# Start-up tensor-engine filler, DMA cost model, and issuing queue of mixer C's DRAM round trip

A Trainium2 kernel in Tile, reviewed for correctness before it was run.

## The reference

~~~python
import math
import jax, jax.numpy as jnp
from jax import lax
import numpy as np
D_MODEL = 1024
BATCH = 1
SEQ = 128
DEPTH = 2
DEC_BATCH = 1
DEC_SEQ = 256
PAST_LEN = 128
GRID_W = 64
Q_BLOCK = 128
ROPE_BASE = 10000.0
EPS = 1e-6
A_HEADS = 4
A_KV_HEADS = 2
A_HEAD_DIM = 64
B_HEADS = 4
B_KEY_DIM = 32
B_VAL_DIM = 64
B_GATE_RANK = 16
B_GATE_NORM = 16.0
B_CHUNK = 64
C_HEADS = 4
C_HEAD_DIM = 32
D_HEADS = 4
D_NOPE_DIM = 64
D_ROPE_DIM = 32
D_V_DIM = 64
D_Q_RANK = 192
D_KV_RANK = 128
N_BRANCH = 4
BRANCH_WIDTH = 256
D_FF = 2816
CONV_W = 3
IN_SPLITS = (
    ('a_q', A_HEADS * A_HEAD_DIM), ('a_k', A_KV_HEADS * A_HEAD_DIM), ('a_v', A_KV_HEADS * A_HEAD_DIM),
    ('b_q', B_HEADS * B_KEY_DIM), ('b_k', B_HEADS * B_KEY_DIM), ('b_v', B_HEADS * B_VAL_DIM),
    ('b_r', B_HEADS * B_VAL_DIM), ('b_gf', B_GATE_RANK), ('b_gb', B_GATE_RANK),
    ('c_q', C_HEADS * 2 * C_HEAD_DIM), ('c_k', C_HEADS * 2 * C_HEAD_DIM), ('c_v', C_HEADS * 2 * C_HEAD_DIM),
    ('d_q', D_Q_RANK), ('d_kv', D_KV_RANK), ('d_kr', D_ROPE_DIM),
    ('gates', N_BRANCH * D_MODEL),
)
kernel_name = 'hybrid_diffusion_prefix_trunk_step'
def split_cols(z):
    out = {}
    off = 0
    for name, w in IN_SPLITS:
        out[name] = z[..., off:off + w]
        off += w
    return out
def rmsnorm(x, g):
    xf = x.astype(jnp.float32)
    y = xf * lax.rsqrt(jnp.mean(xf * xf, axis=-1, keepdims=True) + EPS)
    return (y * g.astype(jnp.float32)).astype(x.dtype)
def grid_positions(n):
    rows = n // GRID_W
    t = jnp.arange(rows * GRID_W)
    return (t // GRID_W).astype(jnp.float32), (t % GRID_W).astype(jnp.float32)
def rope_1d(x, pos):
    half = x.shape[-1] // 2
    inv = ROPE_BASE ** (-jnp.arange(half, dtype=jnp.float32) / half)
    ang = pos[:, None] * inv[None, :]
    shape = (1, pos.shape[0]) + (1,) * (x.ndim - 3) + (half,)
    cos = jnp.cos(ang).reshape(shape)
    sin = jnp.sin(ang).reshape(shape)
    xf = x.astype(jnp.float32)
    x1, x2 = xf[..., :half], xf[..., half:]
    return jnp.concatenate([x1 * cos - x2 * sin, x2 * cos + x1 * sin], axis=-1).astype(x.dtype)
def rope_2d(x, row, col):
    r = x.shape[-1] // 2
    return jnp.concatenate([rope_1d(x[..., :r], row), rope_1d(x[..., r:], col)], axis=-1)
def sweep_q_blocks(fn, qs):
    b, sq = qs[0].shape[:2]
    nb = sq // Q_BLOCK
    blocks = tuple(jnp.moveaxis(q.reshape((b, nb, Q_BLOCK) + q.shape[2:]), 1, 0) for q in qs)
    out = jnp.moveaxis(lax.map(fn, blocks), 0, 1)
    return out.reshape((b, sq) + out.shape[3:])
def gqa_attention(q, k, v, scale):
    def block(qb):
        (qb,) = qb
        s = jnp.einsum('bqhgd,bkhd->bhgqk', qb, k).astype(jnp.float32) * scale
        p = jax.nn.softmax(s, axis=-1).astype(v.dtype)
        return jnp.einsum('bhgqk,bkhd->bqhgd', p, v)
    return sweep_q_blocks(block, (q,))
def diff_attention(q, k, v, lam, scale):
    def block(qb):
        (qb,) = qb
        s = jnp.einsum('bqhjd,bkhjd->bhjqk', qb, k).astype(jnp.float32) * scale
        p = jax.nn.softmax(s, axis=-1)
        a = (p[:, :, 0] - lam * p[:, :, 1]).astype(v.dtype)
        return jnp.einsum('bhqk,bkhe->bqhe', a, v)
    return sweep_q_blocks(block, (q,))
def gla_scan(q, k, v, logg, s0):
    f32 = jnp.float32
    bsz, n, h, dk = q.shape
    dv = v.shape[-1]
    nc = n // B_CHUNK
    ch = lambda t: t.reshape((bsz, nc, B_CHUNK) + t.shape[2:]).astype(f32)
    qc, kc, vc = ch(q), ch(k), ch(v)
    bc = jnp.cumsum(ch(logg), axis=2)
    b_last = bc[:, :, -1]
    causal = jnp.tril(jnp.ones((B_CHUNK, B_CHUNK), bool))[None, None, :, :, None, None]
    expo = bc[:, :, :, None] - bc[:, :, None, :]
    decay = jnp.exp(jnp.where(causal, expo, -jnp.inf))
    attn = jnp.einsum('bcthd,bcshd,bctshd->bchts', qc, kc, decay)
    o_intra = jnp.einsum('bchts,bcshe->bcthe', attn, vc)
    q_dec = qc * jnp.exp(bc)
    k_dec = kc * jnp.exp(b_last[:, :, None] - bc)
    ds = jnp.einsum('bcshd,bcshe->bchde', k_dec, vc)
    g_last = jnp.exp(b_last)
    def step(s, inp):
        g, d = inp
        return g[..., None] * s + d, s
    s_fin, s_in = lax.scan(step, s0.astype(f32), (jnp.moveaxis(g_last, 1, 0), jnp.moveaxis(ds, 1, 0)))
    s_in = jnp.moveaxis(s_in, 0, 1)
    o_inter = jnp.einsum('bcthd,bchde->bcthe', q_dec, s_in)
    o = (o_intra + o_inter).reshape(bsz, n, h, dv)
    return o.astype(v.dtype), s_fin
def gla_bidir(q, k, v, lg_f, lg_b, s0_f, s0_b):
    o_f, s_f = gla_scan(q, k, v, lg_f, s0_f)
    flip = lambda t: jnp.flip(t, axis=1)
    o_b, s_b = gla_scan(flip(q), flip(k), flip(v), flip(lg_b), s0_b)
    return o_f + flip(o_b), s_f, s_b
def mixing_block(h, p, lam_init, pos, ctx):
    f32 = jnp.float32
    bsz, n, _ = h.shape
    z = split_cols(h @ p['w_in'])
    aq = rmsnorm(z['a_q'].reshape(bsz, n, A_KV_HEADS, A_HEADS // A_KV_HEADS, A_HEAD_DIM), p['a_qnorm_g'])
    ak = rmsnorm(z['a_k'].reshape(bsz, n, A_KV_HEADS, A_HEAD_DIM), p['a_knorm_g'])
    av = z['a_v'].reshape(bsz, n, A_KV_HEADS, A_HEAD_DIM)
    bq = z['b_q'].reshape(bsz, n, B_HEADS, B_KEY_DIM) * (B_KEY_DIM ** -0.5)
    bk = z['b_k'].reshape(bsz, n, B_HEADS, B_KEY_DIM)
    bv = z['b_v'].reshape(bsz, n, B_HEADS, B_VAL_DIM)
    lg_f = (jax.nn.log_sigmoid((z['b_gf'] @ p['b_gate_w_fwd'] + p['b_gate_b_fwd']).astype(f32)) / B_GATE_NORM).reshape(bsz, n, B_HEADS, B_KEY_DIM)
    lg_b = (jax.nn.log_sigmoid((z['b_gb'] @ p['b_gate_w_bwd'] + p['b_gate_b_bwd']).astype(f32)) / B_GATE_NORM).reshape(bsz, n, B_HEADS, B_KEY_DIM)
    cq = z['c_q'].reshape(bsz, n, C_HEADS, 2, C_HEAD_DIM)
    ck = z['c_k'].reshape(bsz, n, C_HEADS, 2, C_HEAD_DIM)
    cv = z['c_v'].reshape(bsz, n, C_HEADS, 2 * C_HEAD_DIM)
    dq = (rmsnorm(z['d_q'], p['d_qnorm_g']) @ p['d_w_uq']).reshape(bsz, n, D_HEADS, D_NOPE_DIM + D_ROPE_DIM)
    dckv = rmsnorm(z['d_kv'], p['d_kvnorm_g'])
    dkr = z['d_kr']
    if pos is not None:
        row, col = pos
        aq = rope_2d(aq, row, col)
        ak = rope_2d(ak, row, col)
        cq = rope_2d(cq, row, col)
        ck = rope_2d(ck, row, col)
        dq = jnp.concatenate([dq[..., :D_NOPE_DIM], rope_2d(dq[..., D_NOPE_DIM:], row, col)], axis=-1)
        dkr = rope_2d(dkr, row, col)
    if ctx is None:
        ak_all, av_all, ck_all, cv_all, ckv_all, kr_all = ak, av, ck, cv, dckv, dkr
        s0_f = jnp.zeros((bsz, B_HEADS, B_KEY_DIM, B_VAL_DIM), f32)
        s0_b = s0_f
    else:
        c_ak, c_av, s0_f, s0_b, c_ck, c_cv, c_ckv, c_kr = ctx
        cat = lambda a, b: jnp.concatenate([a.astype(b.dtype), b], axis=1)
        ak_all, av_all = cat(c_ak, ak), cat(c_av, av)
        ck_all, cv_all = cat(c_ck, ck), cat(c_cv, cv)
        ckv_all, kr_all = cat(c_ckv, dckv), cat(c_kr, dkr)
    oa = gqa_attention(aq, ak_all, av_all, A_HEAD_DIM ** -0.5).reshape(bsz, n, BRANCH_WIDTH)
    ob_raw, s_f, s_b = gla_bidir(bq, bk, bv, lg_f, lg_b, s0_f, s0_b)
    ob = (rmsnorm(ob_raw, p['b_onorm_g']) * jax.nn.silu(z['b_r'].reshape(bsz, n, B_HEADS, B_VAL_DIM))).reshape(bsz, n, BRANCH_WIDTH)
    lam = (jnp.exp(jnp.sum(p['c_lq1'].astype(f32) * p['c_lk1'].astype(f32)))
           - jnp.exp(jnp.sum(p['c_lq2'].astype(f32) * p['c_lk2'].astype(f32))) + lam_init)
    oc_raw = diff_attention(cq, ck_all, cv_all, lam, C_HEAD_DIM ** -0.5)
    oc = (rmsnorm(oc_raw, p['c_onorm_g']) * (1.0 - lam_init)).reshape(bsz, n, BRANCH_WIDTH)
    kv_up = (ckv_all @ p['d_w_ukv']).reshape(bsz, -1, D_HEADS, D_NOPE_DIM + D_V_DIM)
    sk = kv_up.shape[1]
    dk_full = jnp.concatenate([kv_up[..., :D_NOPE_DIM],
                               jnp.broadcast_to(kr_all[:, :, None].astype(kv_up.dtype), (bsz, sk, D_HEADS, D_ROPE_DIM))], axis=-1)
    dv_all = kv_up[..., D_NOPE_DIM:]
    od = gqa_attention(dq[:, :, :, None], dk_full, dv_all, (D_NOPE_DIM + D_ROPE_DIM) ** -0.5).reshape(bsz, n, BRANCH_WIDTH)
    branches = jnp.stack([oa, ob, oc, od], axis=2)
    proj = jnp.einsum('bnjw,jwd->bnjd', branches, p['w_branch'])
    gates = jax.nn.sigmoid(z['gates'].reshape(bsz, n, N_BRANCH, D_MODEL).astype(f32)).astype(proj.dtype)
    out = jnp.sum(gates * proj, axis=2) @ p['w_out']
    return out, (ak, av, s_f, s_b, ck, cv, dckv, dkr)
def conv_ffn(h, p):
    u = h @ p['w_ffu']
    g = h @ p['w_ffg']
    up = jnp.pad(u, ((0, 0), (1, 1), (0, 0)))
    w = p['conv_w']
    u = up[:, :-2] * w[0] + up[:, 1:-1] * w[1] + up[:, 2:] * w[2] + p['conv_b']
    return (jax.nn.gelu(u) * g) @ p['w_ffd']
def trunk_layer(x, cvec, p, lam_init, pos, ctx):
    mod = jax.nn.silu(cvec) @ p['w_mod'] + p['b_mod']
    sh1, sc1, g1, sh2, sc2, g2 = jnp.split(mod[:, None, :], 6, axis=-1)
    h = rmsnorm(x, p['norm1_g']) * (1.0 + sc1) + sh1
    mix, cache = mixing_block(h, p, lam_init, pos, ctx)
    x = x + g1 * mix
    h = rmsnorm(x, p['norm2_g']) * (1.0 + sc2) + sh2
    x = x + g2 * conv_ffn(h, p)
    return x, cache
def setup_inputs(seed: int = 0) -> dict:
    key = jax.random.key(seed)
    keys = jax.random.split(key, 64)
    cnt = [0]
    def nrm(shape, scale=1.0):
        k = keys[cnt[0]]
        cnt[0] += 1
        return jax.random.normal(k, shape, jnp.float32) * scale
    def gain(shape):
        return 1.0 + nrm(shape, 0.02)
    in_width = sum(w for _, w in IN_SPLITS)
    L = DEPTH
    return {
        'x_prompt': nrm((BATCH, SEQ, D_MODEL)),
        'x_sample': nrm((DEC_BATCH, DEC_SEQ, D_MODEL)),
        'c': nrm((DEC_BATCH, D_MODEL)),
        'cache_a_k': nrm((DEC_BATCH, L, PAST_LEN, A_KV_HEADS, A_HEAD_DIM)),
        'cache_a_v': nrm((DEC_BATCH, L, PAST_LEN, A_KV_HEADS, A_HEAD_DIM)),
        'state_b_fwd': nrm((DEC_BATCH, L, B_HEADS, B_KEY_DIM, B_VAL_DIM), 0.5),
        'state_b_bwd': nrm((DEC_BATCH, L, B_HEADS, B_KEY_DIM, B_VAL_DIM), 0.5),
        'cache_c_k': nrm((DEC_BATCH, L, PAST_LEN, C_HEADS, 2, C_HEAD_DIM)),
        'cache_c_v': nrm((DEC_BATCH, L, PAST_LEN, C_HEADS, 2 * C_HEAD_DIM)),
        'cache_d_ckv': nrm((DEC_BATCH, L, PAST_LEN, D_KV_RANK)),
        'cache_d_krope': nrm((DEC_BATCH, L, PAST_LEN, D_ROPE_DIM)),
        'c_ctx': nrm((D_MODEL,)),
        'w_mod': nrm((L, D_MODEL, 6 * D_MODEL), 0.5 * D_MODEL ** -0.5),
        'b_mod': nrm((L, 6 * D_MODEL), 0.02),
        'norm1_g': gain((L, D_MODEL)),
        'norm2_g': gain((L, D_MODEL)),
        'w_in': nrm((L, D_MODEL, in_width), D_MODEL ** -0.5),
        'a_qnorm_g': gain((L, A_HEAD_DIM)),
        'a_knorm_g': gain((L, A_HEAD_DIM)),
        'b_gate_w_fwd': nrm((L, B_GATE_RANK, B_HEADS * B_KEY_DIM), B_GATE_RANK ** -0.5),
        'b_gate_b_fwd': nrm((L, B_HEADS * B_KEY_DIM), 0.1),
        'b_gate_w_bwd': nrm((L, B_GATE_RANK, B_HEADS * B_KEY_DIM), B_GATE_RANK ** -0.5),
        'b_gate_b_bwd': nrm((L, B_HEADS * B_KEY_DIM), 0.1),
        'b_onorm_g': gain((L, B_VAL_DIM)),
        'c_lq1': nrm((L, C_HEAD_DIM), 0.1),
        'c_lk1': nrm((L, C_HEAD_DIM), 0.1),
        'c_lq2': nrm((L, C_HEAD_DIM), 0.1),
        'c_lk2': nrm((L, C_HEAD_DIM), 0.1),
        'c_onorm_g': gain((L, 2 * C_HEAD_DIM)),
        'd_qnorm_g': gain((L, D_Q_RANK)),
        'd_w_uq': nrm((L, D_Q_RANK, D_HEADS * (D_NOPE_DIM + D_ROPE_DIM)), D_Q_RANK ** -0.5),
        'd_kvnorm_g': gain((L, D_KV_RANK)),
        'd_w_ukv': nrm((L, D_KV_RANK, D_HEADS * (D_NOPE_DIM + D_V_DIM)), D_KV_RANK ** -0.5),
        'w_branch': nrm((L, N_BRANCH, BRANCH_WIDTH, D_MODEL), BRANCH_WIDTH ** -0.5),
        'w_out': nrm((L, D_MODEL, D_MODEL), D_MODEL ** -0.5),
        'w_ffu': nrm((L, D_MODEL, D_FF), D_MODEL ** -0.5),
        'w_ffg': nrm((L, D_MODEL, D_FF), D_MODEL ** -0.5),
        'conv_w': nrm((L, CONV_W, D_FF), CONV_W ** -0.5),
        'conv_b': nrm((L, D_FF), 0.02),
        'w_ffd': nrm((L, D_FF, D_MODEL), D_FF ** -0.5),
        'final_g': gain((D_MODEL,)),
    }
def reference(x_prompt, x_sample, c, cache_a_k, cache_a_v, state_b_fwd, state_b_bwd, cache_c_k, cache_c_v,
              cache_d_ckv, cache_d_krope, c_ctx, w_mod, b_mod, norm1_g, norm2_g, w_in, a_qnorm_g, a_knorm_g,
              b_gate_w_fwd, b_gate_b_fwd, b_gate_w_bwd, b_gate_b_bwd, b_onorm_g, c_lq1, c_lk1, c_lq2, c_lk2,
              c_onorm_g, d_qnorm_g, d_w_uq, d_kvnorm_g, d_w_ukv, w_branch, w_out, w_ffu, w_ffg, conv_w, conv_b,
              w_ffd, final_g):
    pos = grid_positions(x_sample.shape[1])
    xp, xs = x_prompt, x_sample
    ctx_vec = c_ctx[None, :]
    caches = []
    for l in range(DEPTH):
        p = {
            'w_mod': w_mod[l], 'b_mod': b_mod[l], 'norm1_g': norm1_g[l], 'norm2_g': norm2_g[l],
            'w_in': w_in[l], 'a_qnorm_g': a_qnorm_g[l], 'a_knorm_g': a_knorm_g[l],
            'b_gate_w_fwd': b_gate_w_fwd[l], 'b_gate_b_fwd': b_gate_b_fwd[l],
            'b_gate_w_bwd': b_gate_w_bwd[l], 'b_gate_b_bwd': b_gate_b_bwd[l], 'b_onorm_g': b_onorm_g[l],
            'c_lq1': c_lq1[l], 'c_lk1': c_lk1[l], 'c_lq2': c_lq2[l], 'c_lk2': c_lk2[l], 'c_onorm_g': c_onorm_g[l],
            'd_qnorm_g': d_qnorm_g[l], 'd_w_uq': d_w_uq[l], 'd_kvnorm_g': d_kvnorm_g[l], 'd_w_ukv': d_w_ukv[l],
            'w_branch': w_branch[l], 'w_out': w_out[l], 'w_ffu': w_ffu[l], 'w_ffg': w_ffg[l],
            'conv_w': conv_w[l], 'conv_b': conv_b[l], 'w_ffd': w_ffd[l],
        }
        lam_init = 0.8 - 0.6 * math.exp(-0.3 * l)
        xp, cache_l = trunk_layer(xp, ctx_vec, p, lam_init, None, None)
        caches.append(cache_l)
        ctx_l = (cache_a_k[:, l], cache_a_v[:, l], state_b_fwd[:, l], state_b_bwd[:, l],
                 cache_c_k[:, l], cache_c_v[:, l], cache_d_ckv[:, l], cache_d_krope[:, l])
        xs, _ = trunk_layer(xs, c, p, lam_init, pos, ctx_l)
    y_prompt = rmsnorm(xp, final_g)
    y_sample = rmsnorm(xs, final_g)
    stack = lambda i: jnp.stack([cl[i] for cl in caches], axis=1)
    new_a_k = stack(0)
    new_a_v = stack(1)
    new_b_fwd = stack(2)
    new_b_bwd = stack(3)
    new_c_k = stack(4)
    new_c_v = stack(5)
    new_d_ckv = stack(6)
    new_d_krope = stack(7)
    return (y_prompt, y_sample, new_a_k, new_a_v, new_b_fwd, new_b_bwd, new_c_k, new_c_v, new_d_ckv, new_d_krope)
_drawn_inputs = setup_inputs
def setup_inputs(seed=0):
    import zlib
    import numpy as np
    out = dict(_drawn_inputs(seed))
    spreads = {}
    factors = {'cache_a_k': 5.836,
     'cache_a_v': 4.765,
     'state_b_fwd': 8.0,
     'state_b_bwd': 8.0,
     'cache_d_ckv': 4.856,
     'cache_d_krope': 8.0,
     'norm2_g': 5.965,
     'a_qnorm_g': 8.0,
     'a_knorm_g': 8.547,
     'b_onorm_g': 8.0,
     'c_lq1': 8.0,
     'c_lk1': 8.0,
     'c_lq2': 3.078,
     'c_lk2': 3.757,
     'c_onorm_g': 8.0,
     'd_qnorm_g': 8.0,
     'd_kvnorm_g': 2.667,
     'conv_b': 8.0}
    for name, (base, spread) in spreads.items():
        noise = np.random.default_rng([zlib.crc32(name.encode()), seed]).standard_normal(out[name].shape)
        drawn = base * np.exp(spread * noise) if base else spread * noise
        out[name] = __import__('jax').numpy.asarray(drawn.astype(out[name].dtype))
    for name, factor in factors.items():
        out[name] = (out[name] * factor).astype(out[name].dtype)
    return out
~~~

## The kernel before

This version passed the check below.

Parts that the change does not touch are left out, as marked.

~~~python
import math
from collections import Counter
import numpy as np
import concourse.bass as bass
from concourse import mybir
from concourse._compat import with_exitstack
F32 = mybir.dt.float32
F32R = mybir.dt.float32r
I32 = mybir.dt.int32
U8 = mybir.dt.uint8
AF = mybir.ActivationFunctionType
ALU = mybir.AluOpType
AX = mybir.AxisListType
PSUM = bass.MemoryType.PSUM
L = 2
NT = 384
EPS = 1e-6
NF = 22
FD = (8, 7, 7)
SEG = ((0, 128), (128, 384))
CS0 = dict(ident=(0, 128), ones=(128, 128), sel=(256, 2), cvec=(258, 16))
NCS0 = 274
CST = dict(trif=(0, 128), trib=(128, 128), bd=(256, 256), cos_a=(512, 128), sin_a=(640, 128), cos_c=(768, 64),
           sin_c=(832, 64), eye2=(896, 32), hm=(928, 4), one2=(932, 33))
NCST = 965
VEC = dict(n1=(0, 8), n2=(8, 8), bmod=(16, 96), cw=(112, 66), cb=(178, 22), fg=(200, 8))
NVEC = 208
GAN = dict(ga=(0, 128), gb=(128, 64), gc=(192, 64), gdq=(256, 192), gdk=(448, 128), lqk=(576, 128), avc=(704, 128))
NGAN = 832
PKD = dict(uq0=(0, 384), uq1=(384, 384), ukv=(768, 512))
PKE = dict(sf=(0, 256), sb=(256, 256), gw=(512, 256))
NPKD, NPKE = 1280, 768
NMSK = 128 + 5 * 32
FK = 3
NU = NT + 2
UW = 448
NE = 13
NW = 16
NMR = 8
OPT = (1, 0, 0, 3, 0)
PR = dict(conv=3, mod=6, fin=0, norm=5, D=2, A=1, B=6, C=4, sq=4, un=5, fc=4)
Q = 1.0
LATS = (210.0, 130.0, 210.0)
MN = 4, 6
MS = (0, 5), (1, 0), (1, 1), (1, 2), (1, 3), (1, 4), (1, 5)
MG = ((0, 2), (0, 3), (0, 4)), MS[:MN[0]], MS[MN[0]:MN[1]], MS[MN[1]:]
TICK = 3413.0
WIN, THIN = 4500.0, 0.3
RC = (0.6127977038364543, -2.043313830363309, 1.8766171890415242)
TABLES = {AF.Exp: "EX", AF.Tanh: "EXGE", AF.Ln: "LN", AF.Gelu_apprx_tanh: "GE"}
class Op:
    def __init__(self, eng, fn, f, args, kw):
        aps = [(k, v) for k, v in list(enumerate(args)) + list(kw.items()) if isinstance(v, bass.AP)]
        self.eng, self.fn, self.f, self.args, self.kw = eng, fn, f, args, kw
        self.outs = [v for k, v in aps if k in (0, "out", "accum_out")]
        self.ins = [v for k, v in aps if k not in (0, "out", "accum_out")]
        self.cost = self.price()
        self.func = TABLES.get(args[2]) if fn == "activation" else None
        self.rows = self.ins[0].shape[0] / 128 if eng == "P" else 0
        self.thin = self.rows == 0.25
        if self.rows and self.outs[0].free_size() == 2:
            self.rows = 0.02
    def price(self):
        out, ins, n = self.outs[0], self.ins, self.outs[0].free_size()
        if self.eng == "P":
            if self.fn == "transpose":
                return 109.0
            c = max(n / 2.4, 107.0) + 3 if ins[0].dtype == F32R else max(n / 0.6, 213.0)
            return c / 4 + 10 if ins[0].free_size() == 32 else c
        if self.fn == "dma_start":
            return 1000.0 if self.eng == "G" else 470.0
        if self.fn == "tensor_reduce":
            n = ins[0].free_size()
        psum = any(x.space == PSUM for x in ins)
        cols = sum(x.free_size() == 1 for x in ins)
        if self.eng == "S":
            return (51 if psum else 93) + 93 * cols + 0.833 * n
        if self.fn == "reciprocal":
            return 65 + 7.0 * n
        fast = self.fn in ("tensor_copy", "tensor_scalar") and not psum
        return (129 if cols and self.fn in ("scalar_tensor_tensor", "tensor_scalar") else 68) + n * (0.521 if fast else 1.042)
class Either:
    def __init__(self, *ops):
        self.ops = ops
class Engine:
    def __init__(self, key, eng):
        self.key, self.eng = key, eng
    def __getattr__(self, fn):
        f = getattr(self.eng, fn)
        return lambda *args, **kw: Op(self.key, fn, f, args, kw)
class Ask:
    def __init__(self, slots, n, shape, dt):
        self.slots, self.n, self.shape, self.dt = slots, n, shape, dt
class Slots:
    def __init__(self, sched, pool, tags, shape):
        self.sched, self.pool, self.free, self.shape = sched, pool, list(tags), shape
        self.tag, self.last = {}, {}
    def ask(self, n=None, shape=None, dt=F32):
        return Ask(self, n, shape or self.shape, dt)
    def grant(self, a):
        if len(self.free) < (a.n or 1):
            return None
        self.free.sort(key=lambda g: self.sched.last(self.last.get(g)))
        r = []
        for _ in range(a.n or 1):
            g = self.free.pop(0)
            t = self.pool.tile(a.shape, a.dt, tag=g, name=g, bufs=1)
# ... lines 108 to 118 left out
class Sched:
    LAT = dict(zip("PVS", LATS))
    def __init__(self):
        self.t = dict(P=0.0, V=0.0, S=0.0, G=0.0, D=0.0, Q=0.0)
        self.ready, self.touch, self.table = {}, {}, "none"
        self.live, self.seq, self.groups, self.thin = [], 0, Counter(), Counter()
        self.duty = Counter()
    def last(self, name):
        return max(self.touch.get(name, {}).values(), default=0.0)
    def inherit(self, name, old):
        self.touch[name] = dict(self.touch.get(old, {}))
    def swap(self, op):
        return op.func is not None and self.table not in op.func
    def start(self, ops):
        t = 0.0
        for op in ops:
            t = max(t, self.t[op.eng] + (1283.0 if self.swap(op) else 0.0))
            for v in op.ins:
                t = max(t, self.ready.get(v.name, 0.0))
            for v in op.outs:
                for e, x in self.touch.get(v.name, {}).items():
                    if e != op.eng:
                        t = max(t, x)
        return t
    def choose(self, either):
        return min(either.ops, key=lambda op: self.start([op]) + op.cost)
    def rank(self, s):
        if s.either:
            s.ops = [self.choose(s.either)]
        t = self.start(s.ops)
        if s.ops[0].thin and self.thin[t // WIN] > THIN * WIN:
            t = (t // WIN + 1) * WIN
        return t // Q, s.prio(), s.seq
    def emit(self, op):
        b = self.start([op])
        if op.eng == "P":
            i = b // TICK
            cost = op.cost * (1 if self.duty[i - 1] > 0.375 * TICK else 2)
            self.duty[i] += min(cost, (i + 1) * TICK - b) * op.rows
            self.duty[i + 1] += max(0.0, b + cost - (i + 1) * TICK) * op.rows
        else:
            cost = op.cost
        e = self.t[op.eng] = b + cost
        if self.swap(op):
            self.table = op.func[:2]
        if op.thin:
            self.thin[b // WIN] += cost
        if op.fn == "dma_start":
            n = op.outs[0]
            q = max(e + 650, self.t["Q"])
            e = self.t["Q"] = q + n.shape[0] * n.free_size() * 4 / 360.0
            d = e + 900
        else:
            d = e + self.LAT.get(op.eng, 130.0)
        for v in op.outs:
            self.ready[v.name] = d
        for v in op.ins + op.outs:
            self.touch.setdefault(v.name, {})[op.eng] = d
        op.f(*op.args, **op.kw)
    def spawn(self, gen, prio, group=None):
        s = Stream(gen, prio if callable(prio) else lambda: prio, self.seq, group)
        self.seq += 1
        self.groups[group] += 1
        self.live.append(s)
        self.advance(s)
    def advance(self, s, value=None):
        s.ops = s.wait = s.either = None
        try:
            x = s.gen.send(value)
        except StopIteration:
            self.live.remove(s)
            self.groups[s.group] -= 1
            return
        if isinstance(x, Op):
            s.ops = [x]
        elif isinstance(x, Either):
            s.either, s.ops = x, [x.ops[0]]
        elif isinstance(x, list):
            s.ops = x
        else:
            s.wait = x
    def settle(self):
        again = True
        while again:
            again = False
            for s in sorted((s for s in self.live if s.wait is not None), key=lambda s: (s.prio(), s.seq)):
                r = s.wait.slots.grant(s.wait) if isinstance(s.wait, Ask) else s.wait() or None
                if r is not None:
                    self.advance(s, None if r is True else r)
                    again = True
    def run(self):
        while self.live:
            self.settle()
            c = [s for s in self.live if s.ops]
            if not c:
                raise RuntimeError([(s.gen.__name__, s.wait.slots.last if isinstance(s.wait, Ask) else [x.cell_contents for x in s.wait.__closure__ or ()]) for s in self.live])
            s = min(c, key=self.rank)
            for op in s.ops:
# ... lines 217 to 219 left out
def trunk_kernel(es, tc, a, o):
    nc = tc.nc
    sc = Sched()
    V, S, G, PE, SY = (Engine(k, e) for k, e in zip("VSGPD", (nc.vector, nc.scalar, nc.gpsimd, nc.tensor, nc.sync)))
# ... lines 224 to 233 left out
    cp = es.enter_context(tc.tile_pool(name="cp", bufs=1))
    wp = es.enter_context(tc.tile_pool(name="wp", bufs=1))
    ps = es.enter_context(tc.tile_pool(name="ps", bufs=1, space=PSUM))
    wk = es.enter_context(tc.tile_pool(name="wk", bufs=1))
    dp = es.enter_context(tc.tile_pool(name="dp", bufs=1, space=bass.MemoryType.DRAM))
    before = {}
    def T(pool, shape, tag, dt=F32):
        t = pool.tile(shape, dt, tag=tag, name=tag, bufs=1)
        sc.inherit(t.name, before.get(tag))
        before[tag] = t.name
        return t
    def slots(pool, name, n, shape):
        return Slots(sc, pool, [f"{name}{i}" for i in range(n)], shape)
    D, M, X = (slots(ps, n, c, [128, 512]) for n, c in (("d", 3), ("m", 4), ("x", 1)))
    RAW, WH, WL = (slots(wp, n, 3, [128, 1280]) for n in ("raw", "wh", "wl"))
    SQ = slots(wk, "sq", 5, [128, 512])
    TM = slots(wk, "tmp", 2, [128, NT])
    SM = slots(wk, "sm", 3, [128, 4, 24])
    MS = slots(wk, "ms", 1, [128, 256])
# ... lines 253 to 283 left out
    def sub(out, x, y):
        return V.tensor_tensor(out, x, y, op=ALU.subtract)
    def mm(out, lhsT, rhs, start, stop):
        return PE.matmul(out, lhsT=lhsT, rhs=rhs, start=start, stop=stop)
    def tr(out, x):
# ... lines 289 to 291 left out
    def load():
# ... lines 293 to 295 left out
        raw = yield RAW.ask()
        yield SY.dma_start(raw[:, :n], src)
        spawn(conv(i, raw, n), lambda: 0 if i <= st["want"] else PR["conv"])
    def conv(i, raw, n):
# ... lines 300 to 305 left out
    def loader():
        while st["dma"] < len(units):
            yield from load()
    def getw():
# ... lines 310 to 316 left out
    def three(out, wh, wl, xh, xl, first, last):
        yield mm(out, wh, xh, first, False)
        yield mm(out, wl, xh, False, False)
        yield mm(out, wh, xl, False, last)
    def fm(out, w, col, xv, first=True, last=True, need=None):
        h, lo = w
        for i, (xh, xl) in enumerate(xv):
# ... lines 324 to 327 left out
    def tmaj(out, w, col, n, k, t):
        h, lo = w
        c, tk = slice(col, col + n), slice(128 * t, 128 * t + 128)
        yield mm(out, hh[k][:, tk], h[:, c], k == 0, False)
        yield mm(out, hl[k][:, tk], h[:, c], False, False)
        yield mm(out, hh[k][:, tk], lo[:, c], False, k == 7)
    def copy(out, x):
        return Either(S.copy(out, x), V.tensor_copy(out, x))
# ... lines 336 to 340 left out
    def rsqrt(y, x, t, u):
        def prod():
            if t.free_size() <= 4:
                for i in range(t.free_size()):
                    yield V.scalar_tensor_tensor(t[:, i:i + 1], y[:, i:i + 1], u[:, i:i + 1], y[:, i:i + 1], op0=ALU.mult, op1=ALU.mult)
            else:
# ... lines 347 to 357 left out
    def mod_setup():
        cv = C("cvec").rearrange("p (k m) -> p k m", k=8)
        th = T(wk, [128, 8, 2], "th0")
        cm["cw"] = T(mx, [128, 8, 32], "oc")
        yield V.memset(cm["cw"], 0.0)
        yield S.activation(th, cv, AF.Tanh, scale=0.5)
        yield V.scalar_tensor_tensor(th, th, 1.0, cv, op0=ALU.add, op1=ALU.mult)
        yield V.tensor_scalar(cact, th, 0.5, None, op0=ALU.mult)
        yield V.tensor_copy(cm["cw"][:, :, 0:2], cact)
    def mod_fix(l, g, c0, c1):
        d = modT[l][:, 8 * g + c0:8 * g + c1]
# ... lines 369 to 373 left out
    def mods(groups, pool, ph):
        todo = [(l, g, hf, k) for l, g in groups for hf in range(2) for k in range(8)]
        queue = []
        def loads():
            for l, g, hf, k in todo:
                w = yield pool.ask()
                c = 1024 * g + 512 * hf
                yield SY.dma_start(w, a["wmod"][l, 128 * k:128 * k + 128, c:c + 512])
                queue.append(w)
        def finish(l, g, hf, acc):
            p = yield X.ask()
            yield [mm(p[32 * c:32 * c + 32, :128], C("one2")[:, 1 - m:33 - m], acc[m][:, 128 * c:128 * c + 128], m == 0, m == 1)
                   for m in range(2) for c in range(4)]
            done.add(("acc", l, g, hf))
# ... lines 388 to 398 left out
            if ("mod", l, g, 1 - hf) in done:
                done.add(("mod", l, g))
        if not groups:
            return
        yield has(*(("h", ph, k) for k in range(8)))
# ... lines 404 to 581 left out
    def headnorm(d, n, gains):
        g, h = d.shape[1:3]
        sq = yield cm["E"].ask(n=g)
        v = [x[:, :h * n].rearrange("p (h n) -> p h n", h=h) for x in sq]
# ... lines 586 to 613 left out
    def attn(nm, prio, pair_in, qT, kT, v, o2):
        def pair(pr):
            yield from pair_in(pr)
            box = dict(n=0, sent=0)
            def item(h, t):
# ... lines 619 to 622 left out
                if t == 0:
                    yield [mm(pv[:, i], qT(h + i, 0), kT(h + i, 0, 128), True, True) for i in range(2)]
                else:
                    yield mm(pv[:, 0], qT(h, t), kT(h, 128, 512), True, True)
                box["sent"] += 1
                if box["sent"] == 5:
                    done.add((nm, "sent", pr))
                ms = yield cm["ms"].ask()
                m1, s1 = ms[:, 0:n], ms[:, 2:2 + n]
                yield V.tensor_reduce(m1, pv, AX.X, ALU.max, negate=True)
                for i in range(n):
                    yield S.activation(ev[:, i], pv[:, i], AF.Exp, bias=m1[:, i:i + 1], accum_out=s1[:, i:i + 1])
# ... lines 635 to 645 left out
                box["f", h, t] = f, e
                if t and ("f", h ^ 1, t) not in box:
                    return
                if "out" not in box:
                    box["out"] = None
                    yield has((nm, "free", pr))
                    box["out"] = yield M.ask()
                yield lambda: box["out"] is not None
                out = box["out"]
                if t == 0:
                    yield [mm(out[64 * i:64 * i + 64, 0:128], v(h + i, 0), f[:, 128 * i:128 * i + 128], True, True) for i in range(2)]
                    cm["E"].release(e)
                else:
                    q, (f0, e0), (f1, e1) = slice(128 * t, 128 * t + 128), box["f", 2 * pr, t], box["f", 2 * pr + 1, t]
                    yield [mm(out[64 * g:64 * g + 64, q], v(2 * pr + g, i + 1), x[:, 128 * i:128 * i + 128], i == 0, i == 2)
                           for i in range(3) for g, x in ((0, f0), (1, f1))]
                    cm["E"].release(e0, e1)
# ... lines 663 to 676 left out
    def outs(env, j):
        if "o" + j not in env:
            i = "ACDB".index(j) // 2
            env["o" + j] = (T(mx, [128, 2, NT], f"oh{i}", F32R), T(mx, [128, 2, NT], f"ol{i}", F32R))
# ... lines 681 to 709 left out
    def mixer_d(l, env):
# ... lines 711 to 741 left out
        def side():
# ... lines 743 to 746 left out
            for c in range(0, 4, 2):
                p = yield M.ask()
                yield [mm(p[:, 256 * i:256 * i + 256], cT[:, 128 * (c + i):128 * (c + i) + 128], ukv[:, 256:512], True, True) for i in range(2)]
                yield copy(vv[:, c:c + 2], p.rearrange("p (c n) -> p c n", c=2))
                M.release(p)
# ... lines 752 to 754 left out
        for t in range(3):
            p = yield M.ask()
            yield [mm(p[:, :384], dT0[:, 128 * t:128 * t + 128], uq0, True, False),
                   mm(p[:, :384], dT1[:, 128 * t:128 * t + 128], uq1[0:96], False, True)]
            yield S.mul(q[:, t], p[:, :384].rearrange("p (h d) -> p h d", h=4), 96 ** -0.5)
            M.release(p)
# ... lines 761 to 765 left out
        def prep(pr):
# ... lines 767 to 772 left out
            p = yield M.ask()
            yield mm(p, ukv[:, 128 * pr:128 * pr + 128], cT, True, True)
            for i in range(2):
                yield copy(kT[0:64, i], p[64 * i:64 * i + 64, :])
# ... lines 777 to 791 left out
    def mixer_c(l, env):
# ... lines 793 to 801 left out
        yield G.dma_start(cvc, a["cvc"][l])
        nlam = T(mx, [128, 1], "nlam")
        gc = T(mx, [128, 64], "gcs")
        def lam():
            lq = view(gan, GAN, "lqk").rearrange("p (a b d) -> p a b d", a=2, b=2)
            lp = T(wk, [128, 2, 32], "lp")
            le = T(wk, [128, 2], "le")
            yield mul(lp, lq[:, 0], lq[:, 1])
            yield V.tensor_reduce(le, lp, AX.X, ALU.add)
            yield S.activation(le, le, AF.Exp)
            yield sub(nlam, le[:, 1:2], le[:, 0:1])
            yield V.tensor_scalar(nlam, nlam, -lam_init, None, op0=ALU.add)
            yield V.tensor_scalar(gc, view(gan, GAN, "gc"), 1.0 - lam_init, None, op0=ALU.mult)
            done.add(("nlam", l))
        spawn(lam(), PR["C"], "mx")
        dq = T(dp, [512, NT], "dq")
        dk = T(dp, [512, 512], "dk")
        sc_ = 32 ** -0.5
        def qpart():
            for i in range(2):
                p = yield M.ask()
                yield [tr(p[:, 128 * t:128 * t + 128], zqk[0][:, t, 128 * i:128 * i + 128]) for t in range(3)]
                qh, ql = yield cm["E"].ask(n=2, dt=F32R)
                yield S.mul(qh, p[:, :NT], sc_)
                yield V.scalar_tensor_tensor(ql, p[:, :NT], sc_, qh.bitcast(F32), op0=ALU.mult, op1=ALU.subtract)
                M.release(p)
                for j, x in enumerate((qh, ql)):
                    yield SY.dma_start(dq[256 * j + 128 * i:256 * j + 128 * i + 128], x.bitcast(F32))
                cm["E"].release(qh, ql)
            done.add(("dq", l))
        def kpart():
            for i in range(2):
                p = yield M.ask()
                yield [tr(p[:, 128 * t:128 * t + 128], zqk[1][:, t, 128 * i:128 * i + 128]) for t in range(3)]
                kk = T(mx, [128, 2, 512], "rt1", F32R)
                parts = ((0, 128, p[:, 0:128]), (128, 256, ckv[:, i]), (256, 512, p[:, 128:384]))
                for r0, r1, x in parts:
                    yield S.copy(kk[:, 0, r0:r1], x)
                for r0, r1, x in parts:
                    yield sub(kk[:, 1, r0:r1], x, kk[:, 0, r0:r1].bitcast(F32))
                M.release(p)
                for j in range(2):
                    yield SY.dma_start(dk[256 * j + 128 * i:256 * j + 128 * i + 128], kk[:, j].bitcast(F32))
            cm["E"].release(ck)
            done.add(("dk", l))
        def rot(i, part):
            yield from rope(zqk[i][:, 1:3].rearrange("p t (h d) -> p t h d", h=8), 8, 32, C("cos_c"), C("sin_c"))
            yield from part()
        spawn(rot(0, qpart), PR["C"], "mx")
        spawn(rot(1, kpart), PR["C"], "mx")
        oc = T(mx, [128, 3, 4, 64], "oc")
        sent = [0] * 4
        def head(h):
            yield has(("dq", l), ("dk", l))
            if h > 1:
                yield lambda: sent[h - 2] == 3
            q = T(mx, [96, 2, NT], "zC%d" % (h % 2), F32R)
            if h % 2:
                k = T(mx, [96, 512], "kT1", F32R), T(mx, [96, 512], "q31", F32R)
            else:
                kk = T(mx, [96, 2, 512], "rt1", F32R)
                k = kk[:, 0], kk[:, 1]
            for r, (jq, jk) in enumerate(((1, 0), (0, 0), (0, 1))):
                p = slice(32 * r, 32 * r + 32)
                yield SY.dma_start(q[p].bitcast(F32), dq[256 * jq + 64 * h:256 * jq + 64 * h + 64].rearrange("(j p) n -> p j n", j=2))
                if h % 2:
                    for j in range(2):
                        yield SY.dma_start(k[j][p].bitcast(F32), dk[256 * jk + 64 * h + 32 * j:256 * jk + 64 * h + 32 * j + 32])
                else:
                    yield SY.dma_start(kk[p].bitcast(F32), dk[256 * jk + 64 * h:256 * jk + 64 * h + 64].rearrange("(j p) n -> p j n", j=2))
            box = dict(n=0)
            yield has(("C", "free", h))
            for t in range(3):
                spawn(item(h, t, q, k, box), PR["C"], "mx")
        def item(h, t, q, k, box):
            nk, k0 = (128, 0) if t == 0 else (384, 128)
            e = yield cm["E"].ask(n=2)
            ms = yield cm["ms"].ask()
            m1, s1 = ms[:, 0:2], ms[:, 2:4]
            for j in range(2):
                p = yield M.ask()
                yield mm(p[:, :nk], q[:, j, 128 * t:128 * t + 128], k[j][:, k0:k0 + nk], True, True)
                if j:
                    sent[h] += 1
                yield V.tensor_reduce(m1[:, j:j + 1], p[:, :nk], AX.X, ALU.max, negate=True)
                yield S.activation(e[j][:, :nk], p[:, :nk], AF.Exp, bias=m1[:, j:j + 1], accum_out=s1[:, j:j + 1])
                M.release(p)
            yield has(("nlam", l))
            yield V.reciprocal(s1, s1)
            yield mul(s1[:, 1:2], s1[:, 1:2], nlam)
            yield scale(e[1][:, :nk], e[1][:, :nk], s1[:, 1:2])
            yield V.scalar_tensor_tensor(e[0][:, :nk], e[0][:, :nk], s1[:, 0:1], e[1][:, :nk], op0=ALU.mult, op1=ALU.add)
            cm["ms"].release(ms)
            p = yield M.ask()
            at, n = e[1], nk // 128
            yield [tr(p[:, 128 * c:128 * c + 128], e[0][:, 128 * c:128 * c + 128]) for c in range(n)]
            yield copy(at[:, :nk], p[:, :nk])
            M.release(p)
            if "o" not in box:
                box["o"] = None
                box["o"] = yield M.ask()
            yield lambda: box["o"] is not None
            po = box["o"]
            yield [mm(po[:, 64 * t:64 * t + 64], at[:, 128 * c:128 * c + 128], vf(h, c + (t > 0)), c == 0, c == n - 1) for c in range(n)]
            cm["E"].release(*e)
            box["n"] += 1
# ... lines 908 to 928 left out
    def mixer_b(l, env):
# ... lines 930 to 937 left out
        for t in range(3):
            p = yield M.ask()
            yield mm(p[:, :256], gT[:, 128 * t:128 * t + 128], gw[0:33], True, True)
            yield copy(x[:, t], p[:, :256])
            M.release(p)
# ... lines 943 to 949 left out
        for dst, c0, tri in ((bF, 0, "trif"), (bB, 128, "trib")):
            p = yield M.ask()
            yield [mm(p[:, 128 * t:128 * t + 128], x[:, t, c0:c0 + 128], C(tri), True, True) for t in range(3)]
            yield copy(dst, p[:, :NT])
            M.release(p)
# ... lines 955 to 961 left out
        def states():
# ... lines 963 to 982 left out
            for i, (t, b, last) in enumerate(srcs):
                p = yield M.ask()
                yield mm(p[:, :256], kdt[:, i], z[:, t, 0:256], True, True)
                if i < 2:
                    yield S.copy(kvp[:, i], p[:, :256])
# ... lines 988 to 998 left out
        EX = Slots(sc, mx, ["s4", "zD"], [128, 2, NT])
# ... lines 1000 to 1026 left out
        def far(lv, h, ex):
            r = slice(32 * h, 32 * h + 32)
            p = yield M.ask()
            yield [mm(p[:, 128 * t:128 * t + 128], ex[r, 1, 128 * t:128 * t + 128], ex[r, 0, 128 * t:128 * t + 128], True, True)
                   for t in range(3)]
            used(lv, ex)
# ... lines 1033 to 1040 left out
        def near(lv, ex):
            p = yield M.ask()
            for t in range(3):
                yield lambda: len(free) > 0
                x = free.pop(0)
                for h in range(4):
                    src, m = ex[:, 0, 128 * t:128 * t + 128], C("hm")[:, h:h + 1]
                    yield scale(x[:, h], src, m)
                yield [mm(p[32 * b:32 * b + 32, 128 * t:128 * t + 128], ex[:, 1, 128 * t + 32 * b:128 * t + 32 * b + 32],
                          x[:, :, 32 * b:32 * b + 32], True, True) for b in range(4)]
                free.append(x)
            used(lv, ex)
# ... lines 1053 to 1088 left out
        for t in range(3):
# ... lines 1090 to 1092 left out
            if t:
                sf = stt[0] if t == 1 else st2[:, 0]
                sb = stt[1] if t == 2 else st2[:, 1]
                ops += [mm(po[:, :256], qs[:, 2 * t - 2], sf, True, False), mm(po[:, :256], qs[:, 2 * t - 1], sb, False, False)]
            ops += [mm(po[:, 64 * h:64 * h + 64], acc[h][:, c], z[:, t, 64 * h:64 * h + 64], t == 0, t == 0 or h == 3) for h in range(4)]
            yield ops
            yield copy(ob[:, t], po[:, :256].rearrange("p (h d) -> p h d", h=4))
# ... lines 1100 to 1121 left out
    def w_tm(env, name, key, l, n, nu, bank=None, ph=None):
        box, per, bank = {}, 8 // nu, bank or D
        def part(u):
            if u == 0:
# ... lines 1126 to 1142 left out
        w = a[key]
        return [([(w[min(l, w.shape[0] - 1), u], per * n)], lambda u=u: part(u)) for u in range(nu)]
    def w_ad(env, l):
        box = {}
        def part(k):
            if k == 0:
                box["a"] = yield D.ask(n=3)
                box["d"] = cm.pop("dbanks")
            yield has(("h", "A0", k))
            w = yield from getw()
            for t in range(3):
# ... lines 1154 to 1161 left out
    def w_bqk(env, l):
# ... lines 1163 to 1168 left out
        def part(u):
# ... lines 1170 to 1172 left out
            h, lo = w
            for kk in range(4):
                k = 4 * u + kk
                for i in range(2):
                    c = slice(256 * kk + 128 * i, 256 * kk + 128 * i + 128)
                    yield from three(box["p"][i][:, :NT], h[:, c], lo[:, c], *hx[k], k == 0, k == 7)
            freew(w)
# ... lines 1180 to 1183 left out
    def branch(l, j, i, env):
# ... lines 1185 to 1189 left out
        def merge(k, p, g):
# ... lines 1191 to 1197 left out
            if i == 3:
                yield SY.dma_start(xtile(k), a["x"][:, NT * k:NT * k + NT] if l == 0 else xd[:, NT * k:NT * k + NT])
                h, lo = env["m"][k]
                yield from split(h, lo, g)
# ... lines 1202 to 1243 left out
    def conv_f(l, f, p, bank, env):
        cw = VV(l, "cw").rearrange("p (w f) -> p w f", w=3)
        c = yield env["FC"].ask()
        yield S.activation(c, p, AF.Identity, scale=cw[:, 1, f:f + 1], bias=VV(l, "cb")[:, f:f + 1])
        for s, e in SEG:
            yield V.scalar_tensor_tensor(c[:, s + 1:e], p[:, s:e - 1], cw[:, 0, f:f + 1], c[:, s + 1:e], op0=ALU.mult, op1=ALU.add)
            yield V.scalar_tensor_tensor(c[:, s:e - 1], p[:, s + 1:e], cw[:, 2, f:f + 1], c[:, s:e - 1], op0=ALU.mult, op1=ALU.add)
        bank()
        yield S.activation(c, c, AF.Gelu_apprx_tanh)
# ... lines 1253 to 1321 left out
    def opener(env, l):
        def fn():
            nonlocal mx
            cm["pool"] = tc.tile_pool(name="mx", bufs=1)
# ... lines 1326 to 1357 left out
    def closer(env, l):
        def fn():
# ... lines 1360 to 1363 left out
            cm["pool"] = tc.tile_pool(name="fp", bufs=1)
            fp = cm["pool"].__enter__()
            env["FC"] = slots(fp, "fc", 4, [128, NT])
            spawn(mods(MG[2 * l + 1], slots(fp, "mr", NMR, [128, 512]), f"F{l}"), PR["mod"], "fp")
            env["ah"] = T(fp, [128, NF, NT], "act_h", F32R)
            env["al"] = T(fp, [128, NF, NT], "act_l", F32R)
        return fn
    def fclose():
        yield idle("fp")
        yield idle("md")
        cm["pool"].__exit__(None, None, None)
    def startup(env):
        cm["dbanks"] = yield M.ask(n=3)
        pm = Slots(sc, mx, ["pk", "rt2", "s4", "k4", "rt1"], [128, 1024])
        mq, sent = {}, set()
        def mload(i):
            t = yield pm.ask()
            yield SY.dma_start(t, a["wmp"][i // 2, i % 2])
            sent.add(i)
            mq[i] = t
        def mrest():
            for i in range(5, 16):
                yield from mload(i)
        def mk(k):
            yield lambda: 2 * k + 1 in mq
            w = [mq[2 * k], mq[2 * k + 1]]
            p = yield M.ask()
            for i in range(2):
                yield [mm(p[32 * c:32 * c + 32, :256], cm["cw"][:, 4 * i + c], w[i][:, 256 * c:256 * c + 256], i == 0, i == 1) for c in range(4)]
            pm.release(*w)
            sb = yield MS.ask()
            yield S.copy(sb, p[:, :256])
            yield [mm(p[:, 256 + 2 * i:258 + 2 * i], sb[:, 128 * i:128 * i + 128], C("sel"), True, True) for i in range(2)]
            MS.release(sb)
            for i in range(2):
                yield add(modT[0][:, 8 * i + k], p[:, 256 + 2 * i:258 + 2 * i], VV(0, "bmod")[:, 2 * (8 * i + k):2 * (8 * i + k) + 2])
            M.release(p)
            for i in range(2):
                yield from mod_fix(0, i, k, k + 1)
            done.add(("m0", k))
        def consts():
            yield lambda: 15 in sent
            yield SY.dma_start(env["gan"], a["gan"][0])
            yield SY.dma_start(cst, a["cst"])
            mf = yield SQ.ask()
            yield SY.dma_start(mf[:, :NMSK], a["msk"])
            yield SY.dma_start(vec[1], a["vec"][1])
            yield V.tensor_copy(msk, mf[:, :NMSK])
            SQ.release(mf)
        def warm():
            w = T(mx, [128, 128], "zA")
            yield V.memset(w, 1.0)
            p = yield X.ask()
            for _ in range(NW):
                yield mm(p[:, :128], w, w, True, True)
            X.release(p)
        acc = {}
        spawn(warm(), 0)
        yield SY.dma_start(cs0, a["cs0"])
        spawn(mod_setup(), 0)
        for k in range(8):
            yield SY.dma_start(xtile(k), a["x"][:, NT * k:NT * k + NT])
            spawn(sumsq0(k, xs[k], acc), 0)
        for i in range(2):
            yield from mload(i)
        yield SY.dma_start(vec[0], a["vec"][0])
        spawn(stats("A0", False), 0)
        for k in range(8):
            spawn(mk(k), 1)
        norms("A0", 0, 1, 0)
        yield from load()
        for i in range(2, 4):
            yield from mload(i)
        yield from load()
        yield from mload(4)
        spawn(loader(), 0)
        spawn(mrest(), 1)
        spawn(consts(), 6)
    for l in range(L):
        env = {"f": [None] * 8}
        if l:
            for us, fn in u_units("A1", 1, "wbqk"):
                plan(us, fn)
            plan([], fclose)
        plan([], opener(env, l))
# ... lines 1449 to 1465 left out
    def final():
        yield from fclose()
        yp = es.enter_context(tc.tile_pool(name="yp", bufs=1))
        spawn(stats("A2", False), 0)
        m = yield M.ask(n=4)
        m.append((yield X.ask()))
# ... lines 1472 to 1477 left out
        def out(i, t, h):
# ... lines 1479 to 1482 left out
            else:
                yield S.mul(y, p, r)
            yield SY.dma_start(o["y"][128 * t:128 * t + 128, 512 * h:512 * h + 512], y)
        for k in range(8):
            spawn(put(k), 2)
# ... lines 1488 to 1495 left out
_OUTS = dict(y=(NT, 1024), ak=(L, 128, 128), av=(L, 128, 128), bf=(L, 128, 64), bb=(L, 128, 64), ck=(L, 128, 256),
             cv=(L, 128, 256), ckv=(L, 128, 128), kr=(L, 128, 32))
def _constants():
# ... lines 1499 to 1532 left out
    for lv in range(5):
        m[:, 128 + 32 * lv:160 + 32 * lv] = np.tile(xor_mask(16 >> lv, 32)[:32], (4, 1))
    return c0, c, m
def _pack(x):
# ... lines 1537 to 1551 left out
    put(vec, VEC, "bmod", np.repeat(fmv(x["b_mod"]), 2, axis=2))
    put(vec, VEC, "cw", x["conv_w"].reshape(L, 3, NF, 128).transpose(0, 3, 1, 2).reshape(L, 128, 66))
    put(vec, VEC, "cb", fmv(x["conv_b"]))
    put(vec, VEC, "fg", x["final_g"].reshape(8, 128).T[None])
# ... lines 1556 to 1594 left out
    for nm, n in (("aq", 256), ("ak", 128), ("av", 128), ("bq", 128), ("bk", 128), ("bv", 256), ("br", 256), ("bg", 32),
                  ("cq", 256), ("ck", 256), ("cv", 256), ("dq", 192), ("dkv", 128), ("dkr", 32), ("gates", 4096)):
        cols[nm] = w[:, :, off:off + n]
        off += n
    aq = cols["aq"].reshape(L, 1024, 4, 64)[:, :, [0, 2, 1, 3]].reshape(L, 1024, 256)
    wa = np.concatenate([aq, cols["ak"], cols["av"]], 2)
    wd = np.concatenate([cols["dq"], cols["dkr"], cols["dkv"], cols["bg"]], 2)
    d["wad"] = np.concatenate([wa, wd], 2)[0].reshape(8, 128, 896)
    def ktile(v, per):
        n = v.shape[2]
        return v.reshape(L, 8 // per, per, 128, n).transpose(0, 1, 3, 2, 4).reshape(L, 8 // per, 128, per * n)
    d["wa"], d["wd"] = ktile(wa, 2)[1:], ktile(wd, 2)[1:]
# ... lines 1607 to 1631 left out
def kernel(**inputs):
# ... lines 1633 to 1636 left out
    arrays = _pack(x)
    nc = _bacc.Bacc("TRN2", target_bir_lowering=False, num_devices=1, dynamic_dma_scratch_size=8192)
    a = {k: nc.dram_tensor(k + "_in", v.shape, mybir.dt.from_np(v.dtype), kind="ExternalInput").ap() for k, v in arrays.items()}
    o = {k: nc.dram_tensor(k + "_out", s, F32, kind="ExternalOutput").ap() for k, s in _OUTS.items()}
# ... lines 1641 to 1652 left out
~~~

## The change

The fixed burst of 16 warm-up matmuls becomes a low-priority filler that keeps the tensor engine busy until the first normalised tile of layer 0 exists. The list scheduler's DMA model gets a slower rate and a longer latency for the first 12 µs, so that its order fits the start better. Mixer C's stores to and loads from the `dq` and `dk` DRAM tiles move from the sync queue to the gpsimd queue, so that they no longer queue among the weight loads. The eight small modulation matmuls in `mk` are issued as one unbroken group.

~~~diff
--- before.py
+++ after.py
@@ -34,9 +34,9 @@
 FK = 3
 NU = NT + 2
 UW = 448
 NE = 13
-NW = 16
+EARLY = 12000.0
 NMR = 8
 OPT = (1, 0, 0, 3, 0)
 PR = dict(conv=3, mod=6, fin=0, norm=5, D=2, A=1, B=6, C=4, sq=4, un=5, fc=4)
 Q = 1.0
@@ -57,8 +57,9 @@
         self.cost = self.price()
         self.func = TABLES.get(args[2]) if fn == "activation" else None
         self.rows = self.ins[0].shape[0] / 128 if eng == "P" else 0
         self.thin = self.rows == 0.25
+        self.steady = False
         if self.rows and self.outs[0].free_size() == 2:
             self.rows = 0.02
     def price(self):
         out, ins, n = self.outs[0], self.ins, self.outs[0].free_size()
@@ -152,9 +153,9 @@
     def emit(self, op):
         b = self.start([op])
         if op.eng == "P":
             i = b // TICK
-            cost = op.cost * (1 if self.duty[i - 1] > 0.375 * TICK else 2)
+            cost = op.cost * (1 if op.steady or self.duty[i - 1] > 0.375 * TICK else 2)
             self.duty[i] += min(cost, (i + 1) * TICK - b) * op.rows
             self.duty[i + 1] += max(0.0, b + cost - (i + 1) * TICK) * op.rows
         else:
             cost = op.cost
@@ -165,10 +166,10 @@
             self.thin[b // WIN] += cost
         if op.fn == "dma_start":
             n = op.outs[0]
             q = max(e + 650, self.t["Q"])
-            e = self.t["Q"] = q + n.shape[0] * n.free_size() * 4 / 360.0
-            d = e + 900
+            e = self.t["Q"] = q + n.shape[0] * n.free_size() * 4 / (270.0 if b < EARLY else 360.0)
+            d = e + 600 * (b < EARLY) + 900
         else:
             d = e + self.LAT.get(op.eng, 130.0)
         for v in op.outs:
             self.ready[v.name] = d
@@ -825,9 +826,9 @@
                 yield S.mul(qh, p[:, :NT], sc_)
                 yield V.scalar_tensor_tensor(ql, p[:, :NT], sc_, qh.bitcast(F32), op0=ALU.mult, op1=ALU.subtract)
                 M.release(p)
                 for j, x in enumerate((qh, ql)):
-                    yield SY.dma_start(dq[256 * j + 128 * i:256 * j + 128 * i + 128], x.bitcast(F32))
+                    yield G.dma_start(dq[256 * j + 128 * i:256 * j + 128 * i + 128], x.bitcast(F32))
                 cm["E"].release(qh, ql)
             done.add(("dq", l))
         def kpart():
             for i in range(2):
@@ -840,9 +841,9 @@
                 for r0, r1, x in parts:
                     yield sub(kk[:, 1, r0:r1], x, kk[:, 0, r0:r1].bitcast(F32))
                 M.release(p)
                 for j in range(2):
-                    yield SY.dma_start(dk[256 * j + 128 * i:256 * j + 128 * i + 128], kk[:, j].bitcast(F32))
+                    yield G.dma_start(dk[256 * j + 128 * i:256 * j + 128 * i + 128], kk[:, j].bitcast(F32))
             cm["E"].release(ck)
             done.add(("dk", l))
         def rot(i, part):
             yield from rope(zqk[i][:, 1:3].rearrange("p t (h d) -> p t h d", h=8), 8, 32, C("cos_c"), C("sin_c"))
@@ -862,14 +863,14 @@
                 kk = T(mx, [96, 2, 512], "rt1", F32R)
                 k = kk[:, 0], kk[:, 1]
             for r, (jq, jk) in enumerate(((1, 0), (0, 0), (0, 1))):
                 p = slice(32 * r, 32 * r + 32)
-                yield SY.dma_start(q[p].bitcast(F32), dq[256 * jq + 64 * h:256 * jq + 64 * h + 64].rearrange("(j p) n -> p j n", j=2))
+                yield G.dma_start(q[p].bitcast(F32), dq[256 * jq + 64 * h:256 * jq + 64 * h + 64].rearrange("(j p) n -> p j n", j=2))
                 if h % 2:
                     for j in range(2):
-                        yield SY.dma_start(k[j][p].bitcast(F32), dk[256 * jk + 64 * h + 32 * j:256 * jk + 64 * h + 32 * j + 32])
+                        yield G.dma_start(k[j][p].bitcast(F32), dk[256 * jk + 64 * h + 32 * j:256 * jk + 64 * h + 32 * j + 32])
                 else:
-                    yield SY.dma_start(kk[p].bitcast(F32), dk[256 * jk + 64 * h:256 * jk + 64 * h + 64].rearrange("(j p) n -> p j n", j=2))
+                    yield G.dma_start(kk[p].bitcast(F32), dk[256 * jk + 64 * h:256 * jk + 64 * h + 64].rearrange("(j p) n -> p j n", j=2))
             box = dict(n=0)
             yield has(("C", "free", h))
             for t in range(3):
                 spawn(item(h, t, q, k, box), PR["C"], "mx")
@@ -1387,10 +1388,10 @@
         def mk(k):
             yield lambda: 2 * k + 1 in mq
             w = [mq[2 * k], mq[2 * k + 1]]
             p = yield M.ask()
-            for i in range(2):
-                yield [mm(p[32 * c:32 * c + 32, :256], cm["cw"][:, 4 * i + c], w[i][:, 256 * c:256 * c + 256], i == 0, i == 1) for c in range(4)]
+            yield [mm(p[32 * c:32 * c + 32, :256], cm["cw"][:, 4 * i + c], w[i][:, 256 * c:256 * c + 256], i == 0, i == 1)
+                   for i in range(2) for c in range(4)]
             pm.release(*w)
             sb = yield MS.ask()
             yield S.copy(sb, p[:, :256])
             yield [mm(p[:, 256 + 2 * i:258 + 2 * i], sb[:, 128 * i:128 * i + 128], C("sel"), True, True) for i in range(2)]
@@ -1409,17 +1410,19 @@
             yield SY.dma_start(mf[:, :NMSK], a["msk"])
             yield SY.dma_start(vec[1], a["vec"][1])
             yield V.tensor_copy(msk, mf[:, :NMSK])
             SQ.release(mf)
-        def warm():
+        def fill():
             w = T(mx, [128, 128], "zA")
             yield V.memset(w, 1.0)
-            p = yield X.ask()
-            for _ in range(NW):
-                yield mm(p[:, :128], w, w, True, True)
-            X.release(p)
+            p = yield D.ask()
+            while ("h", "A0", 0) not in done:
+                op = mm(p[:, :128], w, w, True, True)
+                op.cost, op.steady = 470.0, True
+                yield op
+            D.release(p)
         acc = {}
-        spawn(warm(), 0)
+        spawn(fill(), 10)
         yield SY.dma_start(cs0, a["cs0"])
         spawn(mod_setup(), 0)
         for k in range(8):
             yield SY.dma_start(xtile(k), a["x"][:, NT * k:NT * k + NT])
~~~

## The check

The check is the build for the chip, then a run in the instruction-level simulator with its race detector on. The run must end, and the outputs must be finite and agree with the reference within bounds. The ways it can end:

A. it passes
B. a data race: two accesses to the same memory (SBUF, PSUM or DRAM) that nothing orders, a PSUM bank conflict among them
C. a semaphore race: a wait that different increments can meet, or an increment or clear that is not ordered with a wait and can change what the wait sees
D. deadlock or hang: instructions wait on each other for ever, whether the build finds the cycle, the simulator stops, or the run times out
E. NaN or inf turns up in an output or on the way
F. wrong values: finite, but they differ from the reference by more than the check allows
G. a read of memory that was never written or still holds another tile's data, or an access out of bounds
H. the build refuses the kernel: no space, an operand or instruction that the hardware rules do not allow, or a check of the builder such as low-precision accumulation
I. the chip stops the program with an error

## The review, before the run

**Filler and its PSUM bank.** `fill` takes one of three `D` banks and keeps it until `("h", "A0", 0)` is in `done`. `w_ad` needs all three: `box["a"] = yield D.ask(n=3)`. A cycle would need the first `h` tile to depend on `D`.
- `mk` uses `M` (four banks, three held as `dbanks`, one left), `MS` and `pm`.
- In the old version `w_ad` could hold all three `D` banks while it waited on `has(("h", "A0", k))`. The norm path therefore should not need `D`.
- The old `warm` borrowed `X`, the only bank of its kind. Moving off it removes contention.
- If `w_ad` got the banks first, `fill` would receive one later, find the key in `done`, issue nothing and release.

**Does the loop end?** Each filler matmul advances the modelled `P` clock by 470 ns. `rank` sorts by start time before priority, so any other op with a finite start is reached. A start of 12 to 20 µs gives roughly 25 to 45 matmuls. The key matches the one `w_ad` waits for. `op.cost` and `op.steady` are set before the op is yielded, and `steady` defaults to False in `Op.__init__`.

**Filler data.** `w` is written by `V.memset(w, 1.0)` before any read. Each matmul has start and stop True and nobody reads the bank. Successive writes come from one in-order engine, and the next owner of the bank starts with its own `start=True`. Tag `zA` now lives longer. Its next owner is probably mixer A's projection output, which needs the `D` banks that `fill` must release first. That tile's creation is not shown.

**`mk`.** The comprehension runs `i` outside and `c` inside, the same order as the two former lists. Each 32-row strip gets `start` at `i == 0` and accumulates at `i == 1`. Four strips are four quadrants, so no `start` clears another's written bits (the Trainium skill, "PSUM — Partial Sum Buffer"). Both weight tiles are present before the group because of `2 * k + 1 in mq`.

**Queue move.**
- The DRAM tiles come from the framework's pool, so write-before-read waits are generated whichever engine issues. `done.add(("dq", l))` and `has(("dq", l), ("dk", l))` still put the stores ahead of the loads in program order.
- Gpsimd DMA may cast. Every operand is `bitcast(F32)` against F32 DRAM, so none does.
- Partitions are in dim 0 on the SBUF side, and `"(j p) n -> p j n"` is applied only on the DRAM side.
- Per layer there are 4 + 4 stores, and loads of 6 + 9 + 6 + 9 = 30. A `q` load has 64 runs of 1536 bytes. A store spreads 128 rows over 16 engines, about 9 descriptors a side (the Trainium skill, "DMA: Bandwidth & Descriptors"). This is small even with `dynamic_dma_scratch_size=8192`, and `G.dma_start(cvc, ...)` already used this queue.
- `cm["E"].release(qh, ql)` follows the issue, as before. Reuse of those tiles is ordered by the framework.
- The heads overwrite `rt1`, `zC0` and `zC1` only after `dq` and `dk` are done. Heads 2 and 3 also wait for `sent[h - 2] == 3`.

**Cost model.** `EARLY` is a module constant and `b` is defined in `emit`. Nothing shown still names `NW`. Only the order of emission changes.

**Least trusted place.** The new costs reshuffle emission around mixer C. Items hold two of the 13 `E` tiles and then ask for `M`, and an output bank is held across three items. Head 1 reuses `kT1` and `q31`, and the guard against their earlier owners is not shown. A guard that held only by timing could show as a slot deadlock. The visible handshakes (`sent`, `done`, `("C", "free", h)`) are conditions rather than timings, so they should survive.

No numerics, shapes or dtypes change.

Chances: A 83%, B 3%, C 2%, D 5%, E 1%, F 2%, G 2%, H 2%, I 0%.

Forecast: A.

## The result

The version passed the check. It also gave the right result on a Trainium2 chip.

## Which parts matter

Each of these was run through the same check:

- the change without its part at lines 829 to 844 (from `yield SY.dma_start(dq[256 * j + 128 * i:256 * j + 128 * i + 128], x.bi`) of the kernel before: passed the check
- the change without its part at lines 866 to 871 (from `yield SY.dma_start(q[p].bitcast(F32), dq[256 * jq + 64 * h:256 * jq + `) of the kernel before: passed the check

## Why

**The queue move.** The `dq` and `dk` tiles are written by eight stores per layer and read back by thirty loads. All of them moved from `SY` to `G`.

Two things order the accesses. In code order, `yield has(("dq", l), ("dk", l))` in `head` keeps every load behind `done.add(("dq", l))` and `done.add(("dk", l))`, which follow the stores. In time, both are tiles of the pool `dp`, so the framework generates the waits on the transfers.

The runs agree with this. With only the stores left on `SY`, the check passed; with only the loads left on `SY`, it passed too. Store and load then sit on different queues, so those passes do not rest on sharing one queue.

A slip here would have been dropping `bitcast(F32)` on a load, whose float32r destination would then make the transfer a cast. Not run.

**Reuse of `rt1`, `zC0` and `zC1`.** Head 0 loads into `rt1` and `zC0`, and head 2 takes the same tags. `yield lambda: sent[h - 2] == 3` holds head 2 until three items have each passed `sent[h] += 1`, which follows the last matmul that reads `q` and `k`. Head 3 follows head 1 in the same way.

On the `G` queue, head 2's loads thus wait on matmuls fed by head 0's loads. Those come earlier in code, so the wait points backwards. Testing for 2 instead of 3 would let a new tile be created while an old reader was still to come. Not run.

**The filler's bank.** `p = yield D.ask()` takes one of three `D` banks. `w_ad` asks for all three, so it waits for `D.release(p)` if `fill` is first. `mk` uses `M`, where three of four banks are held as `dbanks`, so it is not blocked.

Had `fill` taken the last `M` bank, `mk` could not have got one. If the norm needs the modulation, the loop would then never have ended. Not run.

**The filler's end.** The loop tests `("h", "A0", 0)` on every trip. Each trip adds 470 ns to the modelled `P` clock, and `rank` compares start times before priorities. Work with a later start is therefore reached. A cost of zero would leave the filler's start unchanged, and it could win for ever. Not run.

**The filler's tile.** `V.memset(w, 1.0)` comes before any read. If the next `zA` tile is written from the `D` banks, it needs all three and so comes after the last filler matmul. If `w_ad` gets the banks first, `fill` later finds the key in `done` and issues none.

**The `mk` group.** Order and flags are unchanged: each 32-row strip starts at `i == 0` and accumulates at `i == 1`. Another stream can no longer come between the halves in emission order, but `p` belongs to this stream alone, so either form is sound.

**The cost model.** `EARLY`, `steady` and the new rate feed only modelled times. They can change the order of emission, the engine that `choose` picks and, through the sort in `grant`, the slot; the conditions above do not test modelled times.

The filler, the model and the `mk` group were not run separately. The norm path, the planner and the next `zA` owner are left out, so their part rests on the pass and on inference.

## On a chip

The Trainium skill, "DMA: Bandwidth & Descriptors", says that sharing a queue or engine does not order a dependent DMA and that only the full completion count does. Here the chip run gave the right result, which supports the framework's waits for this version. Whether the filler keeps the tensor engine's clock up, or the new order is faster, is shown by nothing above.

## The review in hindsight

The forecast was right. The deciding step on the queue move was "write-before-read waits are generated whichever engine issues". Both runs with one half left on the sync queue bear it out. On the filler, the deciding steps were counting the banks of `D` and `M` against `w_ad`, `mk` and `dbanks`, and noting that `rank` puts start time ahead of priority.

The filler count of 25 to 45 rests on a guessed start time and was not checked, but nothing depends on it. The argument that the norm path does not need `D` is an inference from the old version's `w_ad`, and the review words it as one.

The place it trusted least, the reshuffled order around mixer C, held. Its reason, that the visible handshakes are conditions rather than timings, fits the pass, but the guards it could not see stay unseen. Its line on the cost model, "Only the order of emission changes", left out that `choose` and `grant` also go by modelled times.

## What to carry to other kernels

When DMAs move to another queue, look for what orders each store and its loads apart from the queue. Running the change with only one half moved is a useful test, though a pass is no proof, because the two halves then share no queue. For a filler loop that runs until a flag is set, check that it holds no slot the flag's producer needs and that each trip advances the clock the scheduler sorts by.
